# A change to a kernel

A Trainium2 kernel in raw Bass. Each change is traced through the code before it is run; then its result is given, and at the end why.

## The inputs

From the reference program:

~~~python
D_MODEL = 1024
BATCH = 1
SEQ = 512
DEPTH = 1
N_META = 16
BLOCK = 128
PAD = BLOCK - N_META
WINDOW = 128
A_HEADS = 8
A_KV_HEADS = 2
A_HEAD_DIM = 64
B_HEADS = 8
B_HEAD_DIM = 64
B_Q_RANK = 256
B_KV_RANK = 128
IDX_HEADS = 4
IDX_DIM = 64
TOPK_MAX = 256
N_BUCKETS = 32
MAX_DISTANCE = 128
TOTAL_HEADS = A_HEADS + B_HEADS
D_FF = -(-8 * D_MODEL // (3 * 256)) * 256
EPS = 1e-6
NEG = -1e30
IN_WIDTHS = (A_HEADS * A_HEAD_DIM, A_KV_HEADS * A_HEAD_DIM, A_KV_HEADS * A_HEAD_DIM,
             B_Q_RANK, B_KV_RANK, IDX_HEADS * IDX_DIM, IDX_DIM, IDX_HEADS, 2 * D_MODEL)
IN_SPLITS = tuple(sum(IN_WIDTHS[:i + 1]) for i in range(len(IN_WIDTHS) - 1))
D_IN = sum(IN_WIDTHS)
HEAD_DIM = 64
A_HEADS_2 = D_MODEL // 256
A_V_DIM = 2 * HEAD_DIM
A_WIDTH = A_HEADS_2 * A_V_DIM
B_HEADS_2 = D_MODEL // 128
B_KV_HEADS = max(1, B_HEADS_2 // 4)
B_GROUP = B_HEADS_2 // B_KV_HEADS
B_WIDTH = B_HEADS_2 * HEAD_DIM
D_FF_2 = -(-8 * D_MODEL // (3 * 256)) * 256
VA_W = A_WIDTH
def setup_inputs(seed=0):
    out = dict(first_inputs(seed))
    for name, value in second_inputs(seed + 1).items():
        if name != "x":
            out[name + "_2"] = value
    return out
def setup_inputs(seed=0):
    import zlib
    import numpy as np
    out = dict(_drawn_inputs(seed))
    spreads = {}
    factors = {'b_gates': 8.0,
     'q_norm_g': 8.0,
     'kv_norm_g': 4.826,
     'idx_k_ln_g': 3.27,
     'idx_k_ln_b': 5.704,
     'sinks': 8.0,
     'norm_mix_2': 3.536,
     'lambda_q1_2': 8.0,
     'lambda_k1_2': 3.091,
     'subln_gain_2': 6.679,
     'sink_logits_2': 64.0,
     'norm_ffn_2': 4.061,
     'norm_final_2': 8.052,
     'lambda_q2_2': 8.0,
     'lambda_k2_2': 8.0}
    for name, (base, spread) in spreads.items():
        noise = np.random.default_rng([zlib.crc32(name.encode()), seed]).standard_normal(out[name].shape)
        drawn = base * np.exp(spread * noise) if base else spread * noise
        out[name] = jnp.asarray(drawn.astype(out[name].dtype))
    for name, factor in factors.items():
        out[name] = (out[name] * factor).astype(out[name].dtype)
    return out
~~~

## The kernel

This version passes the check below. Parts that the changes do not touch are left out, as marked.

~~~python
from contextlib import ExitStack
import numpy as np
import concourse.bass as bass
from concourse import mybir
F32 = mybir.dt.float32
F32R = mybir.dt.float32r
BF16 = mybir.dt.bfloat16
I32 = mybir.dt.int32
ACT = mybir.ActivationFunctionType
ALU = mybir.AluOpType
AX_X = mybir.AxisListType.X
P = 128
D = 1024
KD = D // P
SEQ = 512
HT = SEQ // 2
NB = SEQ // P
META = 16
NKEY = META + SEQ
MC = NB
FF = 2816
FPARTS = (8, 8, 6)
assert sum(FPARTS) * P == FF
NFH = max(FPARTS)
# ... lines 25 to 49 left out
def bucket_rows():
    out = []
    for length, far in ((LEN_A, P), (LEN_B, 1 << 20)):
# ... lines 53 to 56 left out
        hot[bucket(dist[live]), live] = 1.0
        hot[BUCKETS, dead] = 1.0
# ... lines 59 to 65 stand in the diff
    counts = [(n - m) // 2 for n, m in zip(FPARTS, GATE_PLAIN)]
    return (l - 1) * sum(counts) + sum(counts[:part])
def gate_pairs(l, part):
    first = gate_pairs_before(l, part)
    return [(p, first + (p - GATE_PLAIN[part]) // 2) for p in range(GATE_PLAIN[part], FPARTS[part], 2)]
def pair_list(l, part):
# ... lines 72 to 77 stand in the diff
          ("kv2", 10, KD, 1), ("qa2", 4, KD, 1), ("qb2", 4, KD, 2),
          ("gates2", 2 * KD, KD, 1), ("br2", 2 * KD, 4, 1), ("out2", KD, KD, 1),
          *feed_forward(2)]
KC = {n: kc for n, _, kc, _ in PHASES}
PAIRS = {n: s // 2 for n, s, _, _ in PHASES}
LOADS = {n: d for n, _, _, d in PHASES}
PAIR0, LOAD0, AFTER = {}, {}, {}
_pairs = _loads = 0
for _i, (_n, _s, _kc, _d) in enumerate(PHASES):
    PAIR0[_n], LOAD0[_n] = _pairs, _loads
# ... lines 88 to 90 left out
POOL_LOW = ("iq1", "aq1", "uq1", "gates1", "qa2", "qb2", "gates2")
ROWS = [("attn_norm_g", KD), ("ffn_norm_g", KD), ("final_norm_g", KD), ("norm_mix_2", KD), ("norm_ffn_2", KD),
        ("norm_final_2", KD), ("b_gates", 2 * KD), ("q_norm_g", 2), ("subln_gain_2", 1)]
ROW = {}
# ... lines 95 to 102 left out
        self.eng, self.sem, self.n, self.off = eng, sem, 0, 0
    def link(self, ins):
        ins.then_inc(self.sem, 1)
        self.n += 1
        self.eng.wait_ge(self.sem, self.off + self.n)
# ... lines 108 to 135 left out
def window2_units():
    for i in range(NB):
        lo, hi = max(i - 1, 0), min(i + 1, NB - 1)
# ... lines 139 to 148 left out
GATE_QUARTERS = {1: [5] + [1] * 7 + [2] * 26, 2: [4] + [2] * 24 + [1] * 10 + [2]}
# ... lines 150 to 170 left out
def build(nc, t, out):
    with ExitStack() as ctx:
        def sem(name):
            return ctx.enter_context(nc.semaphore(name))
# ... lines 175 to 184 left out
        hT = keep("hT", [P, KD, SEQ])
        stage = keep("stage", [P, 2, NFH * P])
# ... lines 187 to 189 left out
        R = Rk[:, META:NKEY]
# ... lines 191 to 213 left out
        st = keep("st", [P, 12, NH])
# ... lines 215 to 271 left out
        on, o4 = at("on", [P, NB, SEQ], o2)
# ... lines 273 to 312 left out
        hid, o = at("hid", [P, 2, NFH, SEQ], ar0, F32R)
        ft, o = at("ft", [P, 5, SEQ], o)
        part_z, o = at("part_z", [P, SEQ], o)
        sums0 = o
        wsum, o = at("wsum", [P, 4 * SEQ], sums0)
# ... lines 318 to 320 left out
        hg, o = at("hg", [P, KD, SEQ], sums0)
        ta, o = at("ta", [P, KD // 2, HT], o)
        tb, o = at("tb", [P, KD // 2, HT], o)
        assert o <= tail
        tanh2, o = at("tanh2", [P, SEQ], tail + 2 * SEQ * 4)
        part_x, o = at("part_x", [P, SEQ], o)
        assert o <= tail + 4 * SEQ * 4
        inner2, _ = at("inner2", [P, SEQ], o)
# ... lines 329 to 332 left out
        psL = ctx.enter_context(nc.psum_tensor("psL", [P, 2, 512], F32))
        psS = ctx.enter_context(nc.psum_tensor("psS", [P, 4, 512], F32))
# ... lines 335 to 351 left out
        def last_bank(half, b):
            return (psS if half else psL)[:, b, 0:HT]
        fA_row = nc.dram_tensor("bias_row_A", [NH, LEN_A], F32).ap()
# ... lines 355 to 360 stand in the diff
        mm = [sem(f"mm{b}") for b in range(2)]
        ev = [sem(f"ev{b}") for b in range(2)]
        x_in = [sem(f"x_in{q}") for q in range(4)]
        dve_own = sem("dve_own")
        pool_own = sem("pool_own")
        meta_in, g1_in, rows_in, tab_in, vec_in, wuk_in, lam_in, lam_sum = [
            sem(n) for n in "meta_in g1_in rows_in tab_in vec_in wuk_in lam_in lam_sum".split()]
        consts, zeros, gvec_t, gvec_ok, x_t, x_high, xT_act, xT_dve, xlo, x_sq, meta_t, metaT_ok, mhi, mlo = [
            sem(n) for n in "consts zeros gvec_t gvec_ok x_t x_high xT_act xT_dve xlo x_sq meta_t metaT_ok mhi mlo".split()]
# ... lines 370 to 380 left out
        for n, unused in (("w1", "meta"), ("la", "es"), ("df", ""), ("w2", "")):
            ph[n] = {k: sem(f"{n}_{k}") for k in "s neg p pt ptx pv meta es on".split() if k != unused}
        oT_mm, o_hi, o_lo = [sem(n) for n in "oT_mm o_hi o_lo".split()]
        mix_ok, mix_hi, mix_lo, t_ok, hid_ok, hid_hi, hid_lo = [
            sem(n) for n in "mix_ok mix_hi mix_lo t_ok hid_ok hid_hi hid_lo".split()]
        h_sq, h_sq2, hg_hi, hg_lo = [sem(n) for n in "h_sq h_sq2 hg_hi hg_lo".split()]
        biasD_ok, biasW_ok, dist_ok, df_sum, y_sq = [
            sem(n) for n in "biasD_ok biasW_ok dist_ok df_sum y_sq".split()]
# ... lines 389 to 397 stand in the diff
        block = ctx.enter_context(nc.Block())
        def by_rows(w, k0=0, kc=None):
            v = w.rearrange("(k p) n -> p k n", p=P)
            return v if kc is None else v[:, k0:k0 + kc, :]
        win1, win2 = by_rows(t["w_in"][0]), by_rows(t["w_in_2"][0])
        @block.sync
        def _(sp):
            def load(name, i, b, src, col, piece=0, width=P):
                kc = KC[name]
                slot = stage[:, b, 0:kc * P].rearrange("p (k n) -> p k n", k=kc)
# ... lines 408 to 413 stand in the diff
                sp.dma_start(xin[:, :, q * XQ:(q + 1) * XQ], t["x"][0].rearrange("(n p) d -> p n d", p=P)[:, :, q * XQ:(q + 1) * XQ]).then_inc(x_in[q], 16)
                if q == 1:
                    load("kv1", 0, 0, win1, kv_cols[0])
            for name, n in ROWS[1:]:
                src = t[name].rearrange("a (k p) -> (a k) p", p=P) if len(t[name].shape) == 2 else t[name].rearrange("(k p) -> k p", p=P)
                sp.dma_start(rows[ROW[name]:ROW[name] + n, :], src).then_inc(rows_in, 16)
            load("kv1", 0, 1, win1, kv_cols[1])
            sp.dma_start(tab[0:BUCKETS, :], t["rel_bias"]).then_inc(tab_in, 16)
# ... lines 422 to 438 left out
            def layer_rest(l, win, gates_at, wa, wb, wo, wg, wu, wd):
# ... lines 440 to 449 left out
                with sp.Fori(0, PAIRS[f"out{l}"]) as i:
                    for b in range(2):
                        load(f"out{l}", i, b, by_rows(wo), i * (2 * P) + b * P)
# ... lines 453 to 469 stand in the diff
                for b in range(2):
                    load("kv2", i, b, win2, i * (2 * P) + (512 + b * P))
# ... lines 472 to 481 left out
            for n in range(NB):
                by_vector, by_scalar = ((1, 1), (1, 3), (2, 4), (3, 5))[n]
                halves = ((by_vector, by_scalar),) if n % 2 == 0 else ((1, 2), (1, 3)) if n == 1 else ((3, 4), (3, 5))
                for half, (by_vector, by_scalar) in enumerate(halves):
                    sp.wait_ge(fin_ok[0], by_vector)
                    sp.wait_ge(fin_ok[1], by_scalar)
                    cols = slice(half * SEQ, D if len(halves) == 1 else (half + 1) * SEQ)
# ... lines 489 to 491 left out
        def _(pool):
# ... lines 493 to 514 left out
            for l, name in enumerate(("sinks", "sink_logits_2")):
                src = t[name]
                pool.dma_start(sinkb[:, l, :], bass.AP(tensor=src.tensor, offset=0, ap=[[0, P], [1, NH]])).then_inc(vec_in, 16)
            pool.dma_start(kvg[:], bass.AP(tensor=t["kv_norm_g"].tensor, offset=0, ap=[[0, P], [1, P]])).then_inc(vec_in, 16)
            for n, name in enumerate(("idx_k_ln_g", "idx_k_ln_b")):
                pool.dma_start(ikg[:, n, :], bass.AP(tensor=t[name].tensor, offset=0, ap=[[0, P], [1, HD]])).then_inc(vec_in, 16)
            for n, name in enumerate(("lambda_q1_2", "lambda_k1_2", "lambda_q2_2", "lambda_k2_2")):
                pool.dma_start(lam4[:, n, :], bass.AP(tensor=t[name].tensor, offset=0, ap=[[0, P], [1, HD]])).then_inc(lam_in, 16)
            def low(name, i, b):
                pool.wait_ge(hi[b], PAIR0[name] + i + 1)
                n = KC[name] * P
                pool.tensor_tensor(wl[:, b, 0:n], stage[:, b, 0:n], wh[:, b, 0:n].bitcast(F32), ALU.subtract).then_inc(lo[b], 1)
# ... lines 527 to 535 stand in the diff
                pitch = NH * (length + 1)
                src = bass.AP(tensor=dram.tensor, offset=P - 1 + h0 * (length + 1), ap=[[pitch - 1, P], [length + 1, h1 - h0], [1, width]])
                pool.dma_start(tile_[:, h0:h1, :], src).then_inc(signal, 16)
# ... lines 539 to 549 left out
            for i in range(PAIRS["gates1"]):
# ... lines 551 to 554 left out
                    copies(fB_row, fB_dram, LEN_B, 2 * i - 2, 2 * i)
                if i == 0:
# ... lines 557 to 562 stand in the diff
                if j >= 4:
                    pool.wait_ge(ph["la"]["neg"], j - 3)
                pool.tensor_tensor(biasM[:, j % 4, 0:K], biasB[:, h, NKEY - K:NKEY], selm[:, i, 0:K], ALU.subtract).then_inc(biasM_ok, 1)
            la_units = list(latent_units())
# ... lines 567 to 585 stand in the diff
                      allow_small_or_imprecise_dtypes=True).then_inc(dist_ok, 1)
            def bias_unit(j):
# ... lines 588 to 630 left out
            for u in range(2, 16):
# ... lines 632 to 634 left out
                elif u < 4:
# ... lines 636 to 643 stand in the diff
            act.dma_start(rows[0:KD, :], t["attn_norm_g"].rearrange("a (k p) -> (a k) p", p=P)).then_inc(g1_in, 16)
            act.dma_start(metain[:, 0, :], t["meta_tokens"]).then_inc(meta_in, 16)
            act.dma_start(metain[:, 1, :], t["meta_tokens_2"]).then_inc(meta_in, 16)
            def high(name, i, b):
                act.wait_ge(w_in[b], 16 * (LOAD0[name] + LOADS[name]) + i * (16 * LOADS[name]))
# ... lines 649 to 719 left out
            def relu_of(u0, u1):
                for u in range(u0, u1):
# ... lines 722 to 725 left out
                    src = logit_banks(u)
# ... lines 727 to 820 left out
            def branches(l):
                name, m0 = f"br{l}", (l - 1) * KD
                def pair(i, last):
# ... lines 824 to 837 left out
            def squares_and_gain(name, norm, grow):
                def chunk(i, b):
                    act.wait_ge(ev[b], PAIR0[name] + i + 1)
                    act.wait_ge(h_sq2, 2 * i + (squares_cleared(norm) + b))
                    act.activation(hn[:, 0, bass.ds(2 * i + b, 1), META:], hT[:, bass.ds(2 * i + b, 1), :], ACT.Copy,
                                   scale=gvec[:, bass.ds(2 * i + (grow + b), 1)]).then_inc(hg_hi, 1)
                    act.activation(sq[:], hT[:, bass.ds(2 * i + b, 1), :], ACT.Square).then_inc(h_sq, 1)
                    act.activation(hg[:, bass.ds(2 * i + b, 1), :], hT[:, bass.ds(2 * i + b, 1), :], ACT.Copy,
                                   scale=gvec[:, bass.ds(2 * i + (grow + b), 1)]).then_inc(hg_ok, 1)
                def pair(i, last):
                    high(name, i, 1)
                    chunk(i, 0)
                    high_next(name, i, last)
                    chunk(i, 1)
                with act.Fori(0, PAIRS[name] - 1) as i:
# ... lines 853 to 859 stand in the diff
                act.activation(wsh[:, cols], wsum[:, cols], ACT.Copy).then_inc(ws_hi, 1)
            def second_high(name, i):
                act.wait_ge(w_in[1], 16 * (LOAD0[name] + LOADS[name]) + i * (16 * LOADS[name]))
                act.wait_ge(mm[1], PAIR0[name] + i)
                act.activation(wh[:, 1, SEQ:2 * SEQ], stage[:, 1, SEQ:2 * SEQ], ACT.Copy).then_inc(hi[1], 1)
# ... lines 865 to 873 stand in the diff
                if plain:
                    high(name, 0, 1)
                    high_next(name, 0, False)
                for i in range(plain):
                    if i:
                        high_next(name, i, False)
                    act.wait_ge(ev[0], PAIR0[name] + i + 1)
                    act.activation(ft[:, 1, :], ft[:, 0, :], ACT.Tanh, scale=0.5).then_inc(t_ok, 1)
# ... lines 882 to 887 left out
                    else:
                        sum_high(entries[0][1], 0)
# ... lines 890 to 905 stand in the diff
                    sum_high(q, 1)
                    act.wait_ge(acc_x, 3 * q + 1)
                    if e:
                        act.wait_ge(ev[0], PAIR0[name] + i)
                    act.activation(part_x[:, 0:HT], x, ACT.Copy).then_inc(out_x, 1)
# ... lines 911 to 913 left out
                    if e:
                        act.wait_ge(ev[1], PAIR0[name] + i)
                    act.activation(part_z[:, HT:], y, ACT.Copy).then_inc(out_y, 1)
# ... lines 917 to 923 stand in the diff
                    act.wait_ge(mm[1], PAIR0[name] + i + 1)
                    act.activation(part_z[:, 0:HT], z, ACT.Copy).then_inc(out_z, 1)
                    if not last:
                        second_high(name, i + 1)
# ... lines 928 to 934 stand in the diff
                second_tile(*entries[-1])
# ... lines 936 to 943 left out
            def chunk1(i, b):
# ... lines 945 to 949 left out
                act.activation(tmp[:, 1, :], hT[:, n, :], ACT.Square,
                               scale=gvec[:, bass.ds(2 * i + (ROW["final_norm_g"] + b), 1)]).then_inc(h_sq, 1)
# ... lines 952 to 1004 left out
            def chunk2(i, b):
# ... lines 1006 to 1008 left out
                act.activation(hgf[:, bass.ds(2 * i + b, 1), :], hT[:, bass.ds(2 * i + b, 1), :], ACT.Copy,
                               scale=gvec[:, bass.ds(2 * i + (ROW["norm_final_2"] + b), 1)]).then_inc(fin_gain, 1)
# ... lines 1011 to 1015 left out
            last = PAIRS[name] - 1
# ... lines 1017 to 1024 left out
            def last_squares(half, b):
                act.wait_ge(last_add, 2 * half + b + 1)
                cols = slice(half * HT, (half + 1) * HT)
                act.activation(tmp[:, b, cols], hT[:, KD - 2 + b, cols], ACT.Square).then_inc(last_sq, 1)
            def last_gain(half, b):
                cols = slice(half * HT, (half + 1) * HT)
# ... lines 1031 to 1049 left out
        def _(v):
# ... lines 1051 to 1053 left out
            def low(name, i, b, by_pool=POOL_LOW):
                if name in by_pool:
                    return
                v.wait_ge(hi[b], PAIR0[name] + i + 1)
                n = KC[name] * P
                v.tensor_tensor(wl[:, b, 0:n], stage[:, b, 0:n], wh[:, b, 0:n].bitcast(F32), ALU.subtract).then_inc(lo[b], 1)
# ... lines 1060 to 1064 left out
            def done(name, i, b):
                v.wait_ge(mm[b], PAIR0[name] + i + 1)
# ... lines 1067 to 1369 left out
                v.tensor_copy(dst[:, i % 2, h * META:(h + 1) * META], cols).then_inc(p["meta"], 1)
# ... lines 1371 to 1397 left out
            def branches(l):
                name, m0 = f"br{l}", (l - 1) * KD
                def pair(i, last):
# ... lines 1401 to 1434 left out
            def out_project(l, norm, hg0, grow):
# ... lines 1436 to 1443 left out
                def pair(i, last):
# ... lines 1445 to 1450 left out
            def new_rms(ssq_count, n0=0, n1=NB, done=None):
                v.wait_ge(ssq_mm, ssq_count)
                dv.link(v.tensor_scalar(st[:, 8, n0:n1], psT[:, 1, n0:n1], 1.0 / D, EPS, ALU.mult, ALU.add))
                rsqrt(st[:, 8, n0:n1], rs[:, n0:n1], n1 - n0, done=done)
            def token_sum(l, n):
# ... lines 1456 to 1483 stand in the diff
                v.tensor_tensor(wsl[:, cols], wsum[:, cols], wsh[:, cols].bitcast(F32), ALU.subtract).then_inc(ws_lo, 1)
            def second_low(name, i):
                v.wait_ge(hi[1], PAIR0[name] + i + 1)
                v.tensor_tensor(wl[:, 1, SEQ:2 * SEQ], stage[:, 1, SEQ:2 * SEQ], wh[:, 1, SEQ:2 * SEQ].bitcast(F32), ALU.subtract).then_inc(lo[1], 1)
# ... lines 1488 to 1503 stand in the diff
                for i in range(first):
                    if i == 0:
                        low(name, i, 1)
# ... lines 1507 to 1510 left out
                        v.tensor_copy(R, psT[:, 1, :]).then_inc(R_ok, 1)
# ... lines 1512 to 1520 left out
                    v.tensor_tensor(ft[:, 0, :], psL[:, 0, :], R, ALU.mult).then_inc(ev[0], 1)
# ... lines 1522 to 1526 left out
                        token_sum(l, 2)
                    elif i == 2:
# ... lines 1529 to 1541 stand in the diff
                    sum_ = ft[:, 3 if up else 2, :]
                    if up:
                        v.wait_ge(hid_ok, f0 + i)
                    v.wait_ge(acc_x, 3 * q + 3)
                    v.wait_ge(out_y, q + 1)
                    v.wait_ge(out_z, q + 1)
                    v.tensor_tensor(sum_.rearrange("p (a t) -> p a t", a=2), x.unsqueeze(1).broadcast_to([P, 2, HT]),
# ... lines 1549 to 1567 stand in the diff
                    sum_ = ft[:, 3 if up else 0, :]
                    if e:
                        second_tile(*entries[e - 1])
                    sum_low(q, 1)
                    if e:
                        last_steps(*entries[e - 1])
                    done(name, i, 0)
                    v.wait_ge(out_x, 2 * q + 1)
# ... lines 1576 to 1582 stand in the diff
                        low(f"dn{l}c", 0, 1)
# ... lines 1584 to 1612 stand in the diff
            swiglu(1, 0, (2, 3))
            down(1, 0)
# ... lines 1615 to 1617 left out
            def end_chunk(i, b):
                n = 2 * i + b
# ... lines 1620 to 1629 stand in the diff
            clear_squares()
            meta_low(2)
            for i in range(PAIRS["dn1c"]):
# ... lines 1633 to 1770 left out
            swiglu(2, 2)
# ... lines 1772 to 1788 stand in the diff
                v.tensor_tensor(sqacc[:, 0, cols], sqacc[:, 0, cols], tmp[:, 0, cols], ALU.add).then_inc(last_sum_ok, 1)
# ... lines 1790 to 1805 left out
            v.tensor_scalar(hgf[:, KD - 2, HT:], hT[:, KD - 2, HT:], gvec[:, g:g + 1], None, ALU.mult).then_inc(fin_gain, 1)
            new_rms(6, 2, 4, (fin_rms, 2))
            rows_out(2)
# ... lines 1809 to 1815 stand in the diff
                kc = KC[name]
                parts = [(psL[:, b, :], META, NKEY)] if x is hn else [(psL[:, b, :], 0, SEQ)]
                if meta:
                    half = NKEY // 2
                    parts = [(psS[:, 2 * b + 1, 0:half], half, NKEY), (psS[:, 2 * b, 0:half], 0, half)]
# ... lines 1821 to 1837 stand in the diff
                    with pe.Fori(first, PAIRS[name]) as i:
                        for b in range(2):
                            product(name, i, b, x, meta=meta)
                else:
                    for i in range(first, PAIRS[name]):
                        for b in range(2):
                            product(name, i, b, x, meta=meta)
            def half_product(dst, weights, c0, x, add=False):
                whi, wlo = weights
                for k in range(KD // 2):
                    cols = slice(c0 + k * P, c0 + (k + 1) * P)
# ... lines 1849 to 1855 stand in the diff
                    return lambda part, k: hn[:, part, k0 + k, META + t0:META + t0 + HT]
                def token_sums(m):
                    return lambda part, k: xt[:, part, m, k, :]
# ... lines 1859 to 1866 stand in the diff
                pe.wait_ge(xt_lo, 4 * l)
                half_product(y, mixed, 0, token_sums(0)).then_inc(acc_y, 1)
                half_product(x1, first, SEQ, rows_of(KD // 2, 0)).then_inc(mm[0], 1)
                pe.wait_ge(out_x, 2 * q + 1)
                half_product(x, mixed, SEQ, token_sums(1), add=True).then_inc(acc_x, 1)
                pe.wait_ge(lo[1], PAIR0[name] + i + 1)
                half_product(z, second, SEQ, token_sums(3)).then_inc(mm[1], 1)
                pe.wait_ge(ws_lo, 2 * q + 2)
                pe.wait_ge(out_y, q + 1)
                half_product(y, mixed, 2 * SEQ, rows_of(KD // 2, HT), add=True).then_inc(acc_y, 1)
                pe.wait_ge(out_x, 2 * q + 2)
                half_product(x, mixed, 3 * SEQ, token_sums(2), add=True).then_inc(acc_x, 1)
# ... lines 1879 to 1920 left out
            def first_part(half, k):
                dst, c0, c1 = ((psS[:, 1, 0:NKEY // 2], NKEY // 2, NKEY), (psS[:, 0, 0:NKEY // 2], 0, NKEY // 2))[half]
# ... lines 1923 to 2161 left out
            def layer_rest(l, ssq0, norm):
# ... lines 2163 to 2179 left out
                product(name, 0, 0, hn, made=(hg_lo, KD * (2 * l - 2)), between={(0, 5): norm_sums})
                product(name, 0, 1, hn, between={(0, 4): norm_spread})
                for i in range(1, GATE_PLAIN[0]):
# ... lines 2183 to 2192 stand in the diff
                pe.wait_ge(R_ok, 3)
                sums(sqacc[:, 0, :], 0)
# ... lines 2195 to 2322 left out
            def rows_back(n):
                for half in range(2):
                    if n == NB - 1 and half:
                        pe.wait_ge(fin_ok[0], 1)
                    for c in range(4):
                        ins = pe.transpose(fin_bank(n, half)[:, c * P:(c + 1) * P], hgf[:, 4 * half + c, n * P:(n + 1) * P], ident[:])
# ... lines 2329 to 2335 stand in the diff
                    product(name, i, b, hid)
            for half in range(2):
                for b in range(2):
                    if half == 0:
                        pe.wait_ge(lo[b], PAIR0[name] + first + 1)
                        pe.wait_ge(ev[b], PAIR0[name] + first)
# ... lines 2342 to 2382 left out
~~~

## The check

Each version is built for the chip and then run in the instruction-level simulator with its race detector on. The run must end, and the outputs must be finite and agree with the reference within bounds. A version can fail by a data race, a semaphore race, a deadlock, NaN or inf, wrong values, a read of memory that it has not written, or a refusal by the build. The simulator fills memory that was never written with NaN and refuses most reads of bytes that still belong to an earlier tile.

## Change 1, to the kernel above

~~~diff
--- before.py
+++ after.py
@@ -59,7 +59,7 @@
         out.append(hot)
     return out
 def feed_forward(l):
-    return [f for ab, n in zip("abc", FPARTS) for f in ((f"gu{l}{ab}", 2 * n, KD, 1), (f"dn{l}{ab}", KD, n, 1))]
+    return [f for ab, n in zip("abc", FPARTS) for f in ((f"gu{l}{ab}", 2 * n, KD, 1), (f"dn{l}{ab}", KD, n, 2))]
 GATE_PLAIN = (4, 0, 0)
 assert all((n - m) % 2 == 0 for n, m in zip(FPARTS, GATE_PLAIN))
 def gate_pairs_before(l, part):
@@ -72,6 +72,19 @@
     return [e for i, n in gate_pairs(l, part) for e in ((i, 2 * n, False), (i + 1, 2 * n + 1, True))]
 def before_part(l, part):
     return (l - 1) * sum(FPARTS) + sum(FPARTS[:part])
+FPAIRS = FF // P // 2
+def first_pair(part):
+    return sum(FPARTS[:part]) // 2
+def tile_col(part, i):
+    return (first_pair(part) + i // 2 + FPAIRS * (i % 2)) * P
+def hid_slot(part, i):
+    return i // 2 + FPARTS[part] // 2 * (i % 2)
+def summed_pairs(part):
+    return first_pair(part) + GATE_PLAIN[part] // 2, first_pair(part) + FPARTS[part] // 2
+def down_before(l, part):
+    return KD * (3 * l - 3 + part)
+SUM_DMAS = 16
+SUMS_AT = (0, 2, 3, 4, 5, 6, 8, 12, 14)
 PHASES = [("kv1", 4, KD, 1), ("bq1", 2, KD, 1), ("iq1", 2, KD, 1), ("aq1", 4, KD, 2), ("uq1", 4, 2, 1),
           ("gates1", 2 * KD, KD, 1), ("br1", 2 * KD, 4, 1), ("out1", KD, KD, 1),
           *feed_forward(1),
@@ -355,6 +368,9 @@
         fB_row = nc.dram_tensor("bias_row_B", [NH, LEN_B], F32).ap()
         fA_dram = nc.dram_tensor("bias_by_distance_A", [P, NH, LEN_A + 1], F32).ap()
         fB_dram = nc.dram_tensor("bias_by_distance_B", [P, NH, LEN_B + 1], F32).ap()
+        w_sums = {(l, m, n): nc.dram_tensor(f"weight_sums_{l}{m}{n}", [D, FPAIRS * P], F32).ap()
+                  for l in (1, 2) for m in "gu" for n in range(2)}
+        w_ffn = {(1, "g"): t["w_ffn_gate"][0], (1, "u"): t["w_ffn_up"][0], (2, "g"): t["w_ff_gate_2"][0], (2, "u"): t["w_ff_up_2"][0]}
         w_in = [sem(f"w_in{b}") for b in range(2)]
         hi = [sem(f"hi{b}") for b in range(2)]
         lo = [sem(f"lo{b}") for b in range(2)]
@@ -389,9 +405,10 @@
         recip_ok, kbm_ok = sem("recip_ok"), sem("kbm_ok")
         gate_rest_in, rest_hi = sem("gate_rest_in"), sem("rest_hi")
         hg_ok, xt_sum, xt_hi, xt_lo = [sem(n) for n in "hg_ok xt_sum xt_hi xt_lo".split()]
-        ws_sum, ws_hi, ws_lo = [sem(n) for n in "ws_sum ws_hi ws_lo".split()]
+        sums_in, ws_hi, ws_lo = [sem(n) for n in "sums_in ws_hi ws_lo".split()]
+        ws_in = [sem(f"ws_in{half}") for half in range(2)]
         acc_x, acc_y, out_x, out_y, out_z, gate_ok = [sem(n) for n in "acc_x acc_y out_x out_y out_z gate_ok".split()]
-        upper_ok, open_ok, gated_ok = [sem(n) for n in "upper_ok open_ok gated_ok".split()]
+        upper_ok = sem("upper_ok")
         fin_gain, fin_rms, fin_out = sem("fin_gain"), sem("fin_rms"), sem("fin_out")
         last_mm, last_add, last_sq, last_sum_ok = sem("last_mm"), sem("last_add"), sem("last_sq"), sem("last_sum_ok")
         fin_t, fin_ok = [sem("fin_t0"), sem("fin_t1")], [sem("fin_ok0"), sem("fin_ok1")]
@@ -408,6 +425,25 @@
                 if piece == 0 and not (name == "kv1" and isinstance(i, int) and i == 0):
                     sp.wait_ge(lo[b], PAIR0[name] + i)
                 sp.dma_start(slot[:, :, piece:piece + width], src[:, :, bass.ds(col, width)]).then_inc(w_in[b], 16)
+            def load_pair(name, i, q, l, m, pair):
+                w = by_rows(w_ffn[l, m])
+                load(name, i, 0, w, pair * P)
+                if q:
+                    sp.wait_ge(ws_lo, 2 * q - 1)
+                sp.dma_start(wsum[:, 0:2 * SEQ].rearrange("p (k n) -> p k n", n=P), by_rows(w_sums[l, m, 0])[:, :, pair * P:(pair + 1) * P]).then_inc(ws_in[0], 16)
+                sp.wait_ge(lo[1], PAIR0[name] + i)
+                sp.dma_start(stage[:, 1, SEQ:2 * SEQ].rearrange("p (k n) -> p k n", n=P),
+                             w[:, KD // 2:, (FPAIRS + pair) * P:(FPAIRS + pair + 1) * P]).then_inc(w_in[1], 16)
+                if q:
+                    sp.wait_ge(ws_lo, 2 * q)
+                sp.dma_start(wsum[:, 2 * SEQ:].rearrange("p (k n) -> p k n", n=P), by_rows(w_sums[l, m, 1])[:, :, pair * P:(pair + 1) * P]).then_inc(ws_in[1], 16)
+            def load_down(name, i, b, wd, part):
+                n = FPARTS[part] // 2
+                sp.wait_ge(lo[b], PAIR0[name] + i)
+                for half in range(2):
+                    rows_ = by_rows(wd, first_pair(part) + FPAIRS * half, n)
+                    sp.dma_start(stage[:, b, half * n * P:(half + 1) * n * P].rearrange("p (k n) -> p k n", k=n),
+                                 rows_[:, :, bass.ds(i * (2 * P) + b * P, P)]).then_inc(w_in[b], 16)
             kv_cols = (1024, 1408, 512, 640)
             XQ = D // 4
             for q in range(4):
@@ -453,17 +489,16 @@
                 for part, ab in enumerate("abc"):
                     f0 = sum(FPARTS[:part])
                     for i in range(GATE_PLAIN[part]):
-                        load(f"gu{l}{ab}", i, 0, by_rows(wg), (f0 + i) * P)
-                        load(f"gu{l}{ab}", i, 1, by_rows(wu), (f0 + i) * P)
+                        load(f"gu{l}{ab}", i, 0, by_rows(wg), tile_col(part, i))
+                        load(f"gu{l}{ab}", i, 1, by_rows(wu), tile_col(part, i))
+                    sp.wait_ge(sums_in, 16 * SUM_DMAS * (3 * l - 3 + part + 1))
+                    if part == 0:
+                        sp.wait_ge(xt_sum, 4 * l)
                     for i, q, up in pair_list(l, part):
-                        if q:
-                            sp.wait_ge(ws_sum, 2 * q)
-                        for b in range(2):
-                            load(f"gu{l}{ab}", i, b, by_rows(wu if up else wg), (f0 + i - up + b) * P)
-                    sp.wait_ge(ws_sum, 2 * q + 2)
+                        load_pair(f"gu{l}{ab}", i, q, l, "u" if up else "g", first_pair(part) + (i - up) // 2)
                     with sp.Fori(0, PAIRS[f"dn{l}{ab}"]) as i:
                         for b in range(2):
-                            load(f"dn{l}{ab}", i, b, by_rows(wd, f0, FPARTS[part]), i * (2 * P) + b * P)
+                            load_down(f"dn{l}{ab}", i, b, wd, part)
             layer_rest(1, win1, GATES1_COL, t["w_branch_a"][0], t["w_branch_b"][0], t["w_out"][0],
                        t["w_ffn_gate"][0], t["w_ffn_up"][0], t["w_ffn_down"][0])
             with sp.Fori(0, PAIRS["kv2"] - 1) as i:
@@ -527,9 +562,25 @@
             def low_pair(name, i):
                 low(name, i, 0)
                 low(name, i, 1)
-            def lows(name):
-                with pool.Fori(0, PAIRS[name]) as i:
-                    low_pair(name, i)
+            def sum_dmas(l, part, first, last):
+                before = SUM_DMAS * (3 * l - 3 + part)
+                t0, t1 = summed_pairs(part)
+                cols = slice(t0 * P, t1 * P)
+                second = slice((FPAIRS + t0) * P, (FPAIRS + t1) * P)
+                upper, lower = slice(0, D // 2), slice(D // 2, D)
+                for n in range(first, last):
+                    if n in (0, 8, 12, 14) and before + n:
+                        pool.wait_ge(sums_in, 16 * (before + n))
+                    m = "gu"[n % 2]
+                    w, s12, s43 = w_ffn[l, m], w_sums[l, m, 0], w_sums[l, m, 1]
+                    to, src = ((s12[upper, cols], w[upper, second]), (s43[lower, cols], w[upper, cols]),
+                               (s12[lower, cols], w[lower, second]), (s43[upper, cols], w[lower, cols]),
+                               (s12[upper, cols], w[lower, second]), (s43[lower, cols], w[upper, second]),
+                               (s12[lower, cols], s43[lower, cols]), (s43[upper, cols], s12[lower, cols]))[n // 2]
+                    if n < 8:
+                        pool.dma_start(to, src).then_inc(sums_in, 16)
+                    else:
+                        pool.dma_start(to, src, accum_op=ALU.add).then_inc(sums_in, 16)
             def copies(row, dram, length, h0, h1):
                 pool.dma_start(dram[:, h0:h1, 0:length], row[h0:h1].unsqueeze(0).broadcast_to([P, h1 - h0, length])).then_inc(f_out, 16)
             def windows(dram, length, tile_, width, h0, h1, signal):
@@ -557,6 +608,7 @@
                     low("gates1", i, 1)
                 else:
                     low_pair("gates1", i)
+                sum_dmas(1, 0, SUMS_AT[i], SUMS_AT[i + 1])
             def mask_bias(j):
                 i, h, K, _ = la_units[j]
                 pool.wait_ge(sel_ok, i + 1)
@@ -567,19 +619,13 @@
             for b in range(2):
                 pool.wait_ge(mm[b], PAIR0["br1"])
             pool.wait_ge(biasB_in, 4 * 16)
+            sum_dmas(1, 0, 14, SUM_DMAS)
             for j in range(len(la_units)):
                 mask_bias(j)
-            def gate_rms(n):
-                for m in range(2):
-                    pool.wait_ge(open_ok, 2 * n + m + 1)
-                    pool.tensor_tensor(ft[:, 2 * m, :], ft[:, 2 * m, :], R, ALU.mult).then_inc(gated_ok, 1)
-            def feed_sums(l):
-                for part, ab in enumerate("abc"):
-                    name, entries = f"gu{l}{ab}", pair_list(l, part)
-                    for i, q, up in entries:
-                        if up:
-                            gate_rms(q // 2)
-            feed_sums(1)
+                if j % 4 == 3:
+                    sum_dmas(1, 1, j // 4, j // 4 + 1)
+            sum_dmas(1, 1, 8, SUM_DMAS)
+            sum_dmas(1, 2, 0, SUM_DMAS)
             pool.wait_ge(ev[1], PAIR0["kv2"] + 1)
             pool.memset(m8d[:, :, 4 * META:], 0.0).then_inc(zeros, 1)
             pool.iota(dist[:], pattern=[[-1, DIST]], base=3 * P, channel_multiplier=1,
@@ -636,8 +682,12 @@
                     bias_window(2 * u - 4, 2 * u - 2)
                 else:
                     bias_window(u - 8, u - 7)
-            lows("gates2")
-            feed_sums(2)
+            for i in range(PAIRS["gates2"]):
+                low_pair("gates2", i)
+                sum_dmas(2, 0, SUMS_AT[i], SUMS_AT[i + 1])
+            sum_dmas(2, 0, 14, SUM_DMAS)
+            sum_dmas(2, 1, 0, SUM_DMAS)
+            sum_dmas(2, 2, 0, SUM_DMAS)
         @block.scalar
         def _(act):
             act.preload_act_table(ACT.Exp)
@@ -853,7 +903,7 @@
                     pair(i, False)
                 pair(PAIRS[name] - 1, True)
             def sum_high(q, half):
-                act.wait_ge(ws_sum, 2 * q + half + 1)
+                act.wait_ge(ws_in[half], 16 * (q + 1))
                 if q:
                     act.wait_ge(acc_x, 3 * (q - 1) + 2 + half)
                 cols = slice(half * KD * P, (half + 1) * KD * P)
@@ -865,9 +915,9 @@
             def token_sum_high(l, n):
                 act.wait_ge(xt_sum, 4 * (l - 1) + n + 1)
                 act.activation(xt[:, 0, TOKEN_SUMS[n]], (ta, tb)[n % 2][:], ACT.Copy).then_inc(xt_hi, 1)
-            def inner_high(i, f0, inner=ft[:, 4, :]):
+            def inner_high(i, part, f0, inner=ft[:, 4, :]):
                 act.wait_ge(hid_ok, f0 + i + 1)
-                act.activation(hid[:, 0, i, :], inner, ACT.Copy).then_inc(hid_hi, 1)
+                act.activation(hid[:, 0, hid_slot(part, i), :], inner, ACT.Copy).then_inc(hid_hi, 1)
             def swiglu(l, part):
                 name, f0, entries = f"gu{l}{'abc'[part]}", before_part(l, part), pair_list(l, part)
                 plain = GATE_PLAIN[part]
@@ -890,16 +940,16 @@
                         second_high(name, entries[0][0])
                     if i == 1:
                         token_sum_high(l, 2)
-                    inner_high(i, f0)
+                    inner_high(i, part, f0)
                 if not plain:
                     sum_high(entries[0][1], 0)
                     second_high(name, entries[0][0])
                 def second_tile(i, q, up):
                     if up:
-                        inner_high(i, f0, inner2[:])
+                        inner_high(i, part, f0, inner2[:])
                     else:
                         act.wait_ge(gate_ok, q + 2)
-                        act.activation(tanh2[:], ft[:, 2, :], ACT.Tanh, scale=0.5).then_inc(t_ok, 1)
+                        act.activation(tanh2[:], ft[:, 2, :], ACT.Tanh, scale=-0.5).then_inc(t_ok, 1)
                 for e, (i, q, up) in enumerate(entries):
                     last = e == len(entries) - 1
                     x, _, y, z = pair_banks(up)
@@ -917,7 +967,7 @@
                     high_next(name, i, last)
                     act.wait_ge(acc_x, 3 * q + 2)
                     if e:
-                        act.wait_ge(upper_ok, q)
+                        act.wait_ge(upper_ok, q + down_before(l, part))
                     act.activation(part_x[:, HT:], x, ACT.Copy).then_inc(out_x, 1)
                     if not last:
                         sum_high(q + 1, 0)
@@ -928,7 +978,7 @@
                     elif part == 2:
                         high(f"dn{l}c", 0, 1)
                     if up:
-                        inner_high(i - 1, f0)
+                        inner_high(i - 1, part, f0)
                     else:
                         act.wait_ge(gate_ok, q + 1)
                         act.activation(ft[:, 1, :], ft[:, 0, :], ACT.Tanh, scale=0.5).then_inc(t_ok, 1)
@@ -1456,28 +1506,21 @@
                 lower, upper = slice(0, KD // 2), slice(KD // 2, KD)
                 if n == 0:
                     v.wait_ge(hg_ok, KD * l)
-                out_, a, b = ((ta, hg[:, lower, HT:], hg[:, lower, 0:HT]), (tb, hg[:, upper, HT:], ta[:]),
-                              (ta, hg[:, upper, 0:HT], tb[:]), (tb, hg[:, upper, HT:], hg[:, lower, HT:]))[n]
-                v.tensor_tensor(out_[:], a, b, ALU.subtract).then_inc(xt_sum, 1)
+                if n == 0:
+                    ins = v.tensor_tensor(ta[:], hg[:, lower, 0:HT], hg[:, lower, HT:], ALU.subtract)
+                elif n == 1:
+                    ins = v.scalar_tensor_tensor(out=tb[:], in0=ta[:], scalar=-1.0, in1=hg[:, upper, HT:], op0=ALU.mult, op1=ALU.subtract)
+                elif n == 2:
+                    ins = v.scalar_tensor_tensor(out=ta[:], in0=tb[:], scalar=-1.0, in1=hg[:, upper, 0:HT], op0=ALU.mult, op1=ALU.subtract)
+                else:
+                    ins = v.tensor_tensor(tb[:], hg[:, upper, HT:], hg[:, lower, HT:], ALU.subtract)
+                ins.then_inc(xt_sum, 1)
                 v.wait_ge(xt_sum, 4 * (l - 1) + n + 1)
             def token_sum_low(l, n):
                 v.wait_ge(xt_hi, 4 * (l - 1) + n + 1)
                 m = TOKEN_SUMS[n]
                 v.tensor_tensor(xt[:, 1, m], (ta, tb)[n % 2][:], xt[:, 0, m].bitcast(F32), ALU.subtract).then_inc(xt_lo, 1)
                 v.wait_ge(xt_lo, 4 * (l - 1) + n + 1)
-            def weight_sums(name, i, q):
-                for b in range(2):
-                    v.wait_ge(w_in[b], 16 * (LOAD0[name] + LOADS[name]) + i * (16 * LOADS[name]))
-                a11, a12 = stage[:, 0, 0:SEQ], stage[:, 0, SEQ:2 * SEQ]
-                a21, a22 = stage[:, 1, 0:SEQ], stage[:, 1, SEQ:2 * SEQ]
-                s1, s2, s4, s3 = [wsum[:, n * SEQ:(n + 1) * SEQ] for n in range(4)]
-                if q:
-                    v.wait_ge(ws_lo, 2 * q)
-                dv.link(v.tensor_tensor(s1, a21, a22, ALU.add))
-                v.tensor_tensor(s2, s1, a11, ALU.subtract).then_inc(ws_sum, 1)
-                v.wait_ge(ws_sum, 2 * q + 1)
-                v.tensor_tensor(s3, a11, a21, ALU.subtract)
-                v.tensor_tensor(s4, a12, s2, ALU.subtract).then_inc(ws_sum, 1)
             def sum_low(q, half):
                 v.wait_ge(ws_hi, 2 * q + half + 1)
                 cols = slice(half * KD * P, (half + 1) * KD * P)
@@ -1488,16 +1531,15 @@
             def opened(i, f0, gated, tanh):
                 v.wait_ge(t_ok, f0 + i + 1)
                 dv.link(v.scalar_tensor_tensor(out=gated, in0=tanh, scalar=1.0, in1=gated, op0=ALU.add, op1=ALU.mult))
-            def times_up(name, i, b, up, f0, gated, between=None):
-                done(name, up, b)
-                v.tensor_tensor(ft[:, 3, :], psL[:, b, :], R, ALU.mult).then_inc(ev[b], 1)
+            def times_up(name, i, f0, gated, between=None):
                 if between:
                     between()
-                v.wait_ge(ev[b], PAIR0[name] + up + 1)
-                v.scalar_tensor_tensor(out=ft[:, 4, :], in0=gated, scalar=0.5, in1=ft[:, 3, :], op0=ALU.mult, op1=ALU.mult).then_inc(hid_ok, 1)
-            def inner_low(i, f0, inner=ft[:, 4, :]):
+                done(name, i, 1)
+                v.scalar_tensor_tensor(out=ft[:, 4, :], in0=gated, scalar=0.5, in1=psL[:, 1, :], op0=ALU.mult, op1=ALU.mult).then_inc(hid_ok, 1)
+                v.memset(st[:, 11, 0:1], 0.0).then_inc(ev[1], 1)
+            def inner_low(i, part, f0, inner=ft[:, 4, :]):
                 v.wait_ge(hid_hi, f0 + i + 1)
-                v.tensor_tensor(hid[:, 1, i, :], inner, hid[:, 0, i, :].bitcast(F32), ALU.subtract).then_inc(hid_lo, 1)
+                v.tensor_tensor(hid[:, 1, hid_slot(part, i), :], inner, hid[:, 0, hid_slot(part, i), :].bitcast(F32), ALU.subtract).then_inc(hid_lo, 1)
             def swiglu(l, part, head=None):
                 name, f0, entries = f"gu{l}{'abc'[part]}", before_part(l, part), pair_list(l, part)
                 first, q0, _ = entries[0]
@@ -1529,13 +1571,11 @@
                         token_sum(l, 3)
                         token_sum_low(l, 2)
                     elif i == first - 1:
-                        weight_sums(name, first, q0)
                         sum_low(q0, 0)
                         second_low(name, first)
-                    times_up(name, i, 1, i, f0, ft[:, 0, :], (lambda: low(name, i + 1, 1)) if i < first - 1 else None)
-                    inner_low(i, f0)
-                def product_of(n, m, i, inner):
-                    v.wait_ge(gated_ok, 2 * n + m + 1)
+                    times_up(name, i, f0, ft[:, 0, :], (lambda: low(name, i + 1, 1)) if i < first - 1 else None)
+                    inner_low(i, part, f0)
+                def product_of(m, inner):
                     v.scalar_tensor_tensor(out=inner, in0=ft[:, 2 * m, :], scalar=0.5, in1=ft[:, 3, :], op0=ALU.mult, op1=ALU.mult).then_inc(hid_ok, 1)
                 def second_tile(i, q, up):
                     x = pair_banks(up)[0]
@@ -1549,19 +1589,19 @@
                                     part_z[:].rearrange("p (a t) -> p a t", a=2), ALU.add).then_inc(ev[1], 1)
                     v.wait_ge(ev[1], PAIR0[name] + i + 1)
                     if up:
-                        product_of(q // 2, 1, i, inner2[:])
+                        product_of(1, inner2[:])
                     else:
                         v.tensor_tensor(sum_, sum_, R, ALU.mult).then_inc(gate_ok, 1)
                         v.wait_ge(gate_ok, q + 2)
                 def last_steps(i, q, up):
                     if up:
-                        inner_low(i - 1, f0)
-                        inner_low(i, f0, inner2[:])
+                        inner_low(i - 1, part, f0)
+                        inner_low(i, part, f0, inner2[:])
                     else:
                         for m in range(2):
                             v.wait_ge(t_ok, f0 + i + m + 1)
                             v.scalar_tensor_tensor(out=ft[:, 2 * m, :], in0=(ft[:, 1, :], tanh2[:])[m], scalar=1.0, in1=ft[:, 2 * m, :],
-                                                   op0=ALU.add, op1=ALU.mult).then_inc(open_ok, 1)
+                                                   op0=ALU.add, op1=ALU.mult)
                 for e, (i, q, up) in enumerate(entries):
                     last = e == len(entries) - 1
                     _, x1, y, _ = pair_banks(up)
@@ -1576,7 +1616,6 @@
                     v.tensor_tensor(sum_[:, 0:HT], x1, part_x[:, 0:HT], ALU.add).then_inc(ev[0], 1)
                     low_next(name, i, last)
                     if not last:
-                        weight_sums(name, i + 1, q + 1)
                         sum_low(q + 1, 0)
                         second_low(name, i + 1)
                     elif part == 2:
@@ -1584,29 +1623,31 @@
                     v.wait_ge(acc_y, 2 * q + 2)
                     v.wait_ge(out_x, 2 * q + 2)
                     v.tensor_tensor(sum_[:, HT:], y, part_x[:, HT:], ALU.add).then_inc(upper_ok, 1)
-                    v.wait_ge(upper_ok, q + 1)
+                    v.wait_ge(upper_ok, q + 1 + down_before(l, part))
                     if up:
-                        product_of(q // 2, 0, i - 1, ft[:, 4, :])
+                        product_of(0, ft[:, 4, :])
                     else:
                         v.tensor_tensor(sum_, sum_, R, ALU.mult).then_inc(gate_ok, 1)
                 second_tile(*entries[-1])
                 last_steps(*entries[-1])
-            def add_down(name, i, b):
+            def add_down(l, part, i, b):
+                name = f"dn{l}{'abc'[part]}"
                 done(name, i, b)
                 n = bass.ds(2 * i + b, 1)
-                v.tensor_tensor(hT[:, n, :], hT[:, n, :], psL[:, b, :], ALU.add).then_inc(ev[b], 1)
+                v.tensor_tensor(ft[:, 2 * b, :], psL[:, b, :], R, ALU.mult).then_inc(upper_ok, 1)
+                v.wait_ge(upper_ok, 2 * i + (2 * gate_pairs_before(l, part + 1) + down_before(l, part) + b + 1))
+                v.tensor_tensor(hT[:, n, :], hT[:, n, :], ft[:, 2 * b, :], ALU.add).then_inc(ev[b], 1)
             def down(l, part):
                 name, nxt = f"dn{l}{'abc'[part]}", f"gu{l}{'abc'[part + 1]}"
                 first, q0, _ = pair_list(l, part + 1)[0]
                 def pair(i, last):
                     low(name, i, 1)
-                    add_down(name, i, 0)
+                    add_down(l, part, i, 0)
                     low_next(name, i, last)
                     if last:
-                        weight_sums(nxt, first, q0)
                         sum_low(q0, 0)
                         second_low(nxt, first)
-                    add_down(name, i, 1)
+                    add_down(l, part, i, 1)
                 pairs(name, pair)
             branches(1)
             out_project(1, 0, 0, ROW["ffn_norm_g"])
@@ -1620,10 +1661,10 @@
                 gain_low(n, 2 * i + (KD + b), g12, 0)
                 add_squares(1, n, sqacc[:], tmp[:])
             def end_pair(i, last):
-                add_down("dn1c", i, 0)
+                add_down(1, 2, i, 0)
                 low_next("dn1c", i, last)
                 end_chunk(i, 0)
-                add_down("dn1c", i, 1)
+                add_down(1, 2, i, 1)
                 if not last:
                     low("dn1c", i + 1, 1)
                 end_chunk(i, 1)
@@ -1772,17 +1813,19 @@
             def last_part(i):
                 if i:
                     low("dn2c", i, 1)
-                add_down("dn2c", i, 0)
+                add_down(2, 2, i, 0)
                 add_squares(3, 2 * i, sqacc[:, 0, :], sq[:])
                 low_next("dn2c", i, False)
-                add_down("dn2c", i, 1)
+                add_down(2, 2, i, 1)
                 if i == PAIRS["dn2c"] - 2:
                     low("dn2c", i + 1, 1)
                 add_squares(3, 2 * i + 1, sqacc[:, 0, :], sq[:])
             def add_last(half, b):
                 v.wait_ge(last_mm, 2 * half + b + 1)
                 x = hT[:, KD - 2 + b, half * HT:(half + 1) * HT]
-                v.tensor_tensor(x, x, last_bank(half, b), ALU.add).then_inc(last_add, 1)
+                scaled = ft[:, 2 * b, half * HT:(half + 1) * HT]
+                dv.link(v.tensor_tensor(scaled, last_bank(half, b), R[:, half * HT:(half + 1) * HT], ALU.mult))
+                v.tensor_tensor(x, x, scaled, ALU.add).then_inc(last_add, 1)
             def last_sum(half):
                 v.wait_ge(last_sq, 2 * half + 1)
                 cols = slice(half * HT, (half + 1) * HT)
@@ -1809,7 +1852,7 @@
             rows_out(3)
         @block.tensor
         def _(pe):
-            def product(name, i, b, x, meta=0, made=None, between={}):
+            def product(name, i, b, x, meta=0, made=None, between={}, order=None):
                 pe.wait_ge(lo[b], PAIR0[name] + i + 1)
                 if not (name == "kv1" and isinstance(i, int) and i == 0):
                     pe.wait_ge(ev[b], PAIR0[name] + i)
@@ -1821,17 +1864,17 @@
                 for m, (dst, c0, c1) in enumerate(parts):
                     if m and meta > 1:
                         pe.wait_ge(mlo, meta - 1)
-                    for k in range(kc):
+                    for done_, k in enumerate(order or range(kc)):
                         if (m, k) in between:
                             between[m, k]()
                         if made and m == 0:
-                            pe.wait_ge(made[0], made[1] + k + 1)
+                            pe.wait_ge(made[0], made[1] + done_ + 1)
                         for n, (w, part) in enumerate(((wh, 0), (wh, 1), (wl, 0))):
-                            ins = pe.matmul(dst, w[:, b, k * P:(k + 1) * P], x[:, part, k, c0:c1], start=k + n == 0, stop=k == kc - 1 and n == 2)
+                            ins = pe.matmul(dst, w[:, b, k * P:(k + 1) * P], x[:, part, k, c0:c1], start=done_ + n == 0, stop=done_ == kc - 1 and n == 2)
                 ins.then_inc(mm[b], 1)
-            def products(name, x, first=0, meta=0, made=None):
+            def products(name, x, first=0, meta=0, made=None, order=None):
                 if made:
-                    product(name, first, 0, x, made=made)
+                    product(name, first, 0, x, made=made, order=order)
                     product(name, first, 1, x)
                     first += 1
                 if PAIRS[name] - first > 2:
@@ -1849,7 +1892,8 @@
                     for n, (w, part) in enumerate(((whi, 0), (whi, 1), (wlo, 0))):
                         ins = pe.matmul(dst, w[:, cols], x(part, k), start=not add and k + n == 0, stop=k == KD // 2 - 1 and n == 2, skip_group_check=True)
                 return ins
-            def tile_pair(name, i, q, up, l):
+            def tile_pair(l, part, e, i, q, up):
+                name = f"gu{l}{'abc'[part]}"
                 first, second, mixed = (wh[:, 0], wl[:, 0]), (wh[:, 1], wl[:, 1]), (wsh[:], wsl[:])
                 x, x1, y, z = pair_banks(up)
                 def rows_of(k0, t0):
@@ -1859,8 +1903,8 @@
                 pe.wait_ge(lo[0], PAIR0[name] + i + 1)
                 for b in range(2):
                     pe.wait_ge(ev[b], PAIR0[name] + i - 1)
-                if q >= 2:
-                    pe.wait_ge(upper_ok, q - 1)
+                if e >= 2:
+                    pe.wait_ge(upper_ok, q - 1 + down_before(l, part))
                     pe.wait_ge(out_z, q - 1)
                 half_product(x, first, 0, rows_of(0, 0)).then_inc(acc_x, 1)
                 pe.wait_ge(ws_lo, 2 * q + 1)
@@ -2183,10 +2227,10 @@
                     for b in range(2):
                         product(name, i, b, hn)
                 for part, ab in enumerate("abc"):
-                    for i, q, up in pair_list(l, part):
-                        tile_pair(f"gu{l}{ab}", i, q, up, l)
+                    for e, entry in enumerate(pair_list(l, part)):
+                        tile_pair(l, part, e, *entry)
                     if (l, ab) != (2, "c"):
-                        products(f"dn{l}{ab}", hid, made=(hid_lo, before_part(l, part)))
+                        products(f"dn{l}{ab}", hid, made=(hid_lo, before_part(l, part)), order=[hid_slot(part, i) for i in range(FPARTS[part])])
             layer_rest(1, 2, 0)
             def sums_of_both():
                 pe.wait_ge(h_sq2, squares_cleared(1) + KD)
@@ -2329,7 +2373,7 @@
                     ins.then_inc(fin_t[half], 1)
             name = "dn2c"
             first = PAIRS[name] - 1
-            product(name, 0, 0, hid, made=(hid_lo, before_part(2, 2)))
+            product(name, 0, 0, hid, made=(hid_lo, before_part(2, 2)), order=[hid_slot(2, i) for i in range(FPARTS[2])])
             product(name, 0, 1, hid)
             for i in range(1, first):
                 for b in range(2):
~~~

### Trace

1. The diff, in order.
- `feed_forward`: LOADS of every dn phase becomes 2.
- New helpers pair tile t with tile 11+t: `tile_col`, `hid_slot`, `summed_pairs`; `down_before` and `SUMS_AT` are new too.
- DRAM `w_sums` tensors are added, with `w_ffn`.
- `ws_sum`, `open_ok`, `gated_ok` go; `sums_in` and `ws_in[2]` come.
- sync: `load_pair` fills stage 0, half of stage 1 and `wsum`; `load_down` uses two DMAs.
- pool: `sum_dmas` forms weight sums in DRAM; `gate_rms` and `feed_sums` go.
- scalar: `sum_high` waits on `ws_in`; tanh2 takes scale -0.5; hid slots; the `upper_ok` offset.
- vector: signs in `token_sum`, no `weight_sums`, `times_up` reads PSUM directly, and R moves to `add_down` and `add_last`, through `ft`.
- tensor: `order` in `product`; `tile_pair` tests `e >= 2`.

2. Layout. FPAIRS is 11; `first_pair` is 0, 4, 8. Part 0 plain tiles i=0..3 take tiles 0, 11, 1, 12. Entry i=4 takes pair 0+4//2=2, and its `up` entry (i-up=4) also 2. `summed_pairs(0)` is (2, 4), so pair 2 is inside. `hid_slot` gives 0,4,1,5,2,6,3,7; `load_down` puts tiles 0..3 in slots 0..3 and 11..14 in 4..7. Part 2 has n=3: tiles 8..10 and 19..21. Weights and hid agree.

3. Are the sums still those the products need? Call the halves a11, a12 (first tile) and a21, a22 (second). DMAs give s12 upper = a21+a22, s43 lower = a11+a21, s12 lower = a22+a11+a21, s43 upper = a12 plus that. The old formulas with a21 and a22 negated give s1 and s2 of opposite sign, s3 and s4 the same. Token sums 0, 1 and 2 are negated: n=1 is `-ta - upper`, which with the new ta is the old value negated; n=2 likewise; n=3 is unchanged. s1, s2 and a22 meet the negated token sums, while s3 meets T3. The slot map `TOKEN_SUMS` is left out, but the products' order fits this. The second tile therefore comes out negated for gate and up alike. Tanh with -0.5 sees the true sign, and the product of two negatives is right.

4. R. `opened` acts on a gate already scaled by R; up stays unscaled. silu(gR)·u goes through down and then times R, a per-token factor on the free axis, so it commutes with the product. `add_down` and `add_last` both apply it, and no other chunk adder is printed. Values agree.

5. DMA order on pool. n=0..7 write distinct quarters; n=8 waits 16·(before+8), n=12 and n=14 likewise. Accumulates read bytes that a full count covers: 12 reads s43 lower from 10, 14 reads s12 lower from 12. The Trainium skill's DMA page states that one DMA does not order another and that only the full completion count shows the data landed; every dependent step has that. n=0 of the next part waits for all before, so sync's threshold 256·k cannot be met by a later part's increments. SUMS_AT has nine entries for eight pairs, ending at 14. Latent units, at four blocks by eight heads, are 32, so j//4 covers 0..7 and then 8..15 follows.

6. Does `wsum` land on live bytes? It is at `sums0`, as is `hg`. Sync waits `xt_sum` 4·l for part 0, when all four vector sums have read hg. Later, the first half waits `ws_lo` 2q-1 and the second 2q, which are vector's last reads, after scalar's. `ws_in[half]` 16(q+1) has one DMA outstanding per half. Closed.

7. Stage 1 receives only columns SEQ:2·SEQ. Readers of an entry's stage 1 are `second_high` and `second_low`, which take exactly those, and the tensor engine's z product reads wh from SEQ onward. No unwritten byte is read.

8. Deadlock at first entry of part 0, i=4. load stage 0 needs lo[0] at PAIR0+4 (`low` of i=3); stage 1 needs lo[1] the same, given by the lambda at i=2. `sum_low` at i=3 needs ws_hi, hence ws_in[0], issued before the lo[1] wait. For part 1, lo[1] of the last down chunk precedes `sum_low` in `pair`. Middle entry q: sync waits ws_lo 2q for the second half, given by `sum_low(q-1,1)` early in entry q-1. No cycle.

9. `upper_ok`. Part 0 has 2 gate pairs, 4 increments; down adds 8; part 1 begins at 4+8, and `down_before(1,1)` is 8 with q=4. In `add_down` for part 0, i=0, b=0: 2·2+0+0+1=5, right. Last i=3, b=1: 4+6+2=12. All increments are vector's.

10. `e >= 2` drops the bank waits for the first two entries of later parts. Down's first product waits hid_lo for every tile, which follows vector's and scalar's evacuation of all entries, so the tensor queue has already passed them.

11. `times_up`: the instruction that reads psL bank 1 increments hid_ok, and ev[1] comes from a memset behind it. Can ev[1] fire while bank 1 is read? The passing code published s3 by the increment on the following s4, so a later vector increment covers an earlier instruction there. The Trainium skill's PSUM page calls the VectorE queue strict FIFO. One PSUM input only. st row 11 is a scratch cell; other users are left out.

12. `last_steps` loses its increments. Its ft writes are read by `product_of(0)` after the `upper_ok` wait and by `product_of(1)` after the ev[1] wait, both from later vector instructions. The Trainium skill's VectorE page says a same-engine read needs a semaphore; these waits are that.

13. `ft` is now live during dn1c and dn2c, where it was idle. Places of hgf, tmp and sqacc are left out, so an overlap cannot be shown. Within ft, slots 0 and 2 have no other reader then. After layer 1's last `add_down`, R is rewritten by vector alone.

14. dn counts: LOADS 2 and two increments of 16 per slot; `high` waits 16·(LOAD0+2)+32·i. `order` keeps start on the first and stop on the last, and hid_lo is awaited in the order produced.

15. No printed line fails. The riskiest new access is the `wsum` DMA over `hg`, closed by `sp.wait_ge(xt_sum, 4 * l)`. The residue is the unseen placement around `ft` and any unseen caller of `lows`. The forecast is a pass.

Verdict before the run: it passes the check (chance of passing: 77 in 100).

### Result

The version passed the check. It also gave the right result on a Trainium2 chip.

## Why change 1 passed

A near version failed with a data race:

~~~text
RaceCondition: Single-core race (core 0)
READ(hg_162) without proper synchronization with prior op WRITE(wsum_159) that updates ws_in0 to 16, but this READ only waited on ws_in0 >= 0. The prior op is SDMA packets on HWDGE queue of SP (qSPDynamicHW) engines 0,1,2,3,4,5,6,7,8,9,10,11,12,13,14,15 (#87 on engine 0).
Prior Instruction I-310 :  SP DMACopy out=[dt.float32@wsum_159_set:[[2048, 128], [128, 8], [1, 128]]] in=[dt.float32@weight_sums_1g0_set+256:[[1408, 128], [180224, 8], [1, 128]]] queue=qSPDynamicHW mode=Copy oob_is_err=True cce_op=AluOpType.bypass single_packet=False ant_dge_precooked=True  update:S[ws_in0]+=16
[cut]
~~~

From that version to this one:

~~~diff
--- before.py
+++ after.py
@@ -493,4 +493,6 @@
                         load(f"gu{l}{ab}", i, 1, by_rows(wu), tile_col(part, i))
                     sp.wait_ge(sums_in, 16 * SUM_DMAS * (3 * l - 3 + part + 1))
+                    if part == 0:
+                        sp.wait_ge(xt_sum, 4 * l)
                     for i, q, up in pair_list(l, part):
                         load_pair(f"gu{l}{ab}", i, q, l, "u" if up else "g", first_pair(part) + (i - up) // 2)
@@ -684,4 +686,5 @@
                 low_pair("gates2", i)
                 sum_dmas(2, 0, SUMS_AT[i], SUMS_AT[i + 1])
+            sum_dmas(2, 0, 14, SUM_DMAS)
             sum_dmas(2, 1, 0, SUM_DMAS)
             sum_dmas(2, 2, 0, SUM_DMAS)
~~~

The riskiest new access is the load of weight sums by DMA. `wsum` is placed at `sums0`, the address where `hg` also starts, and sync now fills it ahead of time. The removed `weight_sums` wrote `wsum` on the vector engine, in the queue that runs `token_sum`; a DMA has no place in that queue.

Layer 1's first entry has `q` = 0, so both `ws_lo` waits are skipped. The first DMA covers `wsum[:, 0:2 * SEQ]`, 1024 floats or 4096 bytes per partition, which is `hg` chunks 0 and 1. `token_sum` 0 and 3 read those chunks, 3 as `hg[:, lower, HT:]`. The line `sp.wait_ge(xt_sum, 4 * l)` holds sync until the fourth sum has finished.

The near version lacks that line. It also lacks `sum_dmas(2, 0, 14, SUM_DMAS)`, a separate fault of layer 2: the pool's next wait, `sums_in` at 16·64, could never be met with 62 DMAs issued. That line cannot make the reported race, which is in layer 1. The message names the write of `wsum` from `weight_sums_1g0_set+256` (pair 2, column 2·128) and a READ of `hg` that "only waited on ws_in0 >= 0". The reading instruction is cut; the only reads of `hg` in the printed code are the vector token sums, which `xt_sum` counts. `sums_in` orders the DMA after the pool's sums, not after those reads. The deciding rule is in the message: a DMA's write and another engine's read of the same bytes need a wait between them. The new wait makes no cycle, because `token_sum(l, 3)` runs at plain tile 2 and the four plain loads come earlier on sync.

The trace in hindsight. The forecast was right. Step 6 decided it: it found `wsum` over `hg` and named `xt_sum` 4·l, the wait whose absence produced the near version's race. Step 8 shows no cycle over `lo` and `ws_lo` but does not test the added `xt_sum` wait; the order of loads closes that. Step 3 rested on the left-out `TOKEN_SUMS`, step 5 on an unseen count of latent units, step 11 on unseen users of `st` row 11, step 13 on unseen placements and writers of `R`. The simulator pass and the chip's right result settle those doubts for this version.

To carry over. When a buffer that shares bytes with another is no longer filled by the engine that reads the other but by a DMA, check that the DMA's queue waits for the last of those reads, above all on the first trip, where the reuse waits are skipped.
